# A change to a kernel

A Trainium2 kernel in raw Bass. Each change is traced through the code before it is run; then its result is given, and at the end why.

## The inputs

From the reference program:

~~~python
D_MODEL = 1024
BATCH = 1
SEQ = 512
DEPTH = 2
HEAD_DIM = 64
N_HEADS = 16
DIL_WINDOWS = (128, 512, 2048)
DIL_RATES = (1, 4, 16)
N_DIL = 3
N_KV_HEADS = 2
CMP_STRIDE = 16
CMP_LEN = 32
CMP_HIDDEN = 128
SEL_BLOCK = 64
N_SELECT = 16
SLIDE_WINDOW = 512
D_FF = 2816
Q_BLOCK = 128
ROPE_THETA = 10000.0
EPS = 1e-6
DEPTH_2 = 1
D_MIX = D_MODEL
D_LRU = D_MIX // 2
D_CONV = D_MIX - D_LRU
LRU_HEADS = 8
LRU_HEAD_DIM = D_LRU // LRU_HEADS
LRU_CONV_WIDTH = 4
LRU_C = 8.0
LRU_A_MIN = 0.9
LRU_A_MAX = 0.999
CONV_GROUPS = 8
CONV_GROUP_DIM = D_CONV // CONV_GROUPS
CONF_KERNEL = 31
PEER_HEADS = 8
PEER_N_KEYS = 128
PEER_N_EXPERTS = PEER_N_KEYS ** 2
PEER_D_QUERY = 256
PEER_HALF = PEER_D_QUERY // 2
PEER_TOPK = 16
PEER_BLOCK = 128
_drawn_inputs = setup_inputs
def setup_inputs(seed=0):
    out = dict(first_inputs(seed))
    for name, value in second_inputs(seed + 1).items():
        if name != "x":
            out[name + "_2"] = value
    return out
def setup_inputs(seed=0):
    import zlib
    import numpy as np
    out = dict(_drawn_inputs(seed))
    spreads = {}
    factors = {'a_q_gain': 6.881,
     'a_k_gain': 7.149,
     'kv_norm_g': 4.644,
     'kv_k_gain': 8.0,
     'b_q_gain': 8.0,
     'lru_b_rg_2': 36.591,
     'lru_b_ig_2': 7.661,
     'conf_norm_g_2': 13.964,
     'conf_norm_b_2': 15.289,
     'beta_lru_2': 17.473,
     'beta_conv_2': 18.682,
     'ffn_norm_g_2': 15.642,
     'final_norm_g_2': 8.694,
     'mix_norm_g_2': 2.744}
    for name, (base, spread) in spreads.items():
        noise = np.random.default_rng([zlib.crc32(name.encode()), seed]).standard_normal(out[name].shape)
        drawn = base * np.exp(spread * noise) if base else spread * noise
        out[name] = __import__('jax').numpy.asarray(drawn.astype(out[name].dtype))
    for name, factor in factors.items():
        out[name] = (out[name] * factor).astype(out[name].dtype)
    return out
~~~

## The kernel

This version passes the check below. Parts that the changes do not touch are left out, as marked.

~~~python
import concourse.bass as bass
import numpy as np
from concourse import mybir
from contextlib import ExitStack
F32 = mybir.dt.float32
F32R = mybir.dt.float32r
BF16 = mybir.dt.bfloat16
U32 = mybir.dt.uint32
ALU = mybir.AluOpType
ACT = mybir.ActivationFunctionType
AX = mybir.AxisListType
P = 128
T = 512
D = 1024
KT = D // P
DFF = 2816
FT = DFF // P
HD = 64
NH = 16
NEG = -1.0e30
EPS = 1e-6
SLAB = 2048
NB = T // P
# ... lines 24 to 39 left out
def scratch(k, ctx, name, shape, dt=F32):
    k.made += 1
    return ctx.enter_context(k.nc.sbuf_tensor(f"{name}_{k.made}", shape, dt))
def signals(k, ctx, prefix, names):
    made = {n: ctx.enter_context(k.nc.semaphore(prefix + n)) for n in names}
    ctx.callback(lambda: [k.nc.gpsimd.sem_clear(sem) for sem in made.values()])
    return made
# ... lines 47 to 93 left out
class Ada:
    def __init__(self, k, ctx, base, ring=ADA_RING):
# ... lines 96 to 116 left out
        k, ve = self.k, self.k.nc.vector
# ... lines 118 to 122 left out
        k, ve = self.k, self.k.nc.vector
# ... lines 124 to 128 left out
    def gains(self, groups):
        k, ve = self.k, self.k.nc.vector
# ... lines 131 to 145 left out
def stage_init(k, d):
    nc = k.nc
    with ExitStack() as ctx:
        par_in, const, ones = signals(k, ctx, "init_", ("par_in", "const", "ones")).values()
        ada = Ada(k, ctx, 0, 2 * KT)
        ring = scratch(k, ctx, "norm_ring", [P, 2, T])
        blk = ctx.enter_context(nc.Block(no_gpsimd_drain=True))
        @blk.sync
        def _(sp):
            sp.dma_start(k.h[:], d["x"]).then_inc(const, 16)
            sp.dma_start(k.cols[:], d["cols"]).then_inc(par_in, 16)
            sp.dma_start(k.ident[:], d["ident"]).then_inc(const, 16)
            sp.wait_ge(const, 32)
            sp.sem_inc(k.n["h"], KT)
            sp.wait_ge(k.init_in[11], 16)
            load_slab(k, sp, 0, 0)
            load_slab(k, sp, 0, 1)
        @blk.gpsimd
        def _(gp):
            ada.load_c(gp, d)
            for m in range(2 * KT):
                ada.load(gp, d, 0, m)
        @blk.scalar
        def _(act):
            ada.silu_c(act)
            for t in range(KT):
                norm_square(k, act, t, t, ring)
            norm_warm(k, act)
            norm_std(k, act)
            split_hi(k, 0, 0)
        @blk.tensor
        def _(pe):
            pe.sem_inc(k.slab_used, 2)
            pe.wait_ge(ones, 1)
            for t in range(KT):
                norm_sum(k, pe, t, ring)
        @blk.vector
        def _(ve):
            ve.sem_inc(k.raw_free, 2)
            ada.credit(ve)
            nc.vector.memset(k.ones[:], 1.0).then_inc(ones, 1)
            ve.wait_ge(ada.s["c"], 1)
            for m in range(2 * KT):
                ada.add(0, m)
                if m == KT:
                    ve.wait_ge(par_in, 16)
                    ada.columns(0, 0)
                if m == 12:
                    norm_rinv(k, ve)
            ada.columns(0, 1)
            ada.gains(2)
            split_lo(k, 0, 0)
# ... lines 198 to 218 left out
        last = k.nc.tensor.matmul(bank(k, SUM_BANK, 1, b), total[:, b * P:(b + 1) * P], k.ones[:, 0:1],
                                  start=b == 0, stop=b == NB - 1)
# ... lines 221 to 224 left out
        last = k.nc.tensor.matmul(bank(k, SUM_BANK, 1, b), ring[:, n % 2, b * P:(b + 1) * P], k.ones[:, 0:1],
                                  start=n == 0 and b == 0, stop=n == KT - 1 and b == NB - 1)
    last.then_inc(k.n["summed"], 1)
def norm_warm(k, act):
    k.nc.scalar.activation(k.r4[:, 2, 0:1], k.ident[:, 0:1], ACT.Sqrt)
# ... lines 230 to 233 left out
    V = k.nc.vector
# ... lines 235 to 241 left out
        last = k.nc.tensor.matmul(bank(k, rb, P, b * P), k.r4[:, 1, b:b + 1].to_broadcast([P, P]), k.ident[:],
                                  start=True, stop=True)
# ... lines 244 to 251 left out
def norm_low(k, ve, stage, gain, shift, rb, permuted=False, between=None):
    V = k.nc.vector
    ve.wait_ge(k.n["r"], k.heads + 1)
    def scaled(t):
        if t > 1:
            ve.wait_ge(k.n["lo"], KT * k.heads + t - 1)
        src, r, dst = k.h[:, t, :], bank(k, rb), stage[:, t % 2, :]
        if permuted:
            src = src.rearrange("p (m r) -> p r m", r=4)
            r = r.rearrange("p (m r) -> p r m", r=4)
            dst = dst.rearrange("p (r m) -> p r m", r=4)
        V.scalar_tensor_tensor(dst, src, gain[:, t:t + 1], r, ALU.mult, ALU.mult).then_inc(k.n["scaled"], 1)
# ... lines 264 to 282 left out
        last = mm(out, k.whi[:, slot, c:c + P], k.xl[:, t, :], start=False, stop=t == KT - 1)
# ... lines 284 to 293 left out
        last = mm(out, k.xl[:, t, r * P:(r + 1) * P], k.whi[:, slot, c:c + n], start=False, stop=t == KT - 1)
    return last
def stage_ffn(k, name, norm, gate, d=None, ada_base=None):
# ... lines 297 to 311 left out
        blk = ctx.enter_context(nc.Block(no_gpsimd_drain=True))
# ... lines 313 to 319 left out
        def _(sp):
            two_step(sp, n_in + n_out, lambda i, c: load_slab(k, sp, i, c), f + 2)
        if ada:
            @blk.gpsimd
            def _(gp):
                ada.load_c(gp, d)
                with gp.Fori(0, 3) as i:
                    for m in range(2 * KT):
                        ada.load(gp, d, i, m)
        @blk.scalar
        def _(act):
            def up(i, c, it):
                act.wait_ge(k.slab_used, 2 * i + f + c + 3)
                act.wait_ge(hid_lo, 2 * i + c + 1)
                nc.scalar.activation(sil[:, c % 2, :], bank(k, c % 2), ACT.Silu).then_inc(silu_ready, 1)
                act.wait_ge(prod_ready, 2 * i + c + 3)
                nc.scalar.activation(hh[:, bass.ds(2 * i + c, 1), :], sil[:, c % 2:c % 2 + 1, :],
                                     ACT.Copy).then_inc(hid_hi, 1)
                split_hi(k, i, f + c + 2)
            norm_high(k, act, sil, norm[1], lambda: split_hi(k, 0, f + 1))
            if ada:
                ada.silu_c(act)
            up_steps(act, up)
            two_step(act, n_out - 1, lambda i, c: split_hi(k, i, c), f + n_in + 2)
            norm_warm(k, act)
            for n, m in enumerate(LAST):
                norm_square(k, act, n, m, sil, total)
            norm_std(k, act)
# ... lines 348 to 433 left out
def bank(k, b, n=T, at=0):
    return k.ps[:, b * T + at:b * T + at + n]
def heads(ap, n=8):
    return ap.rearrange("p (h d) -> p h d", h=n)
def over_heads(ap, n=8):
    return ap.unsqueeze(1).to_broadcast([P, n, ap.shape[1]])
# ... lines 440 to 443 left out
def stage_project_dilated(k, d, hf, norm, qkT, vt, vw, mask):
    nc = k.nc
    f = FIRST["qkv"] + 18 * hf
    with ExitStack() as ctx:
        def sb(name, shape, dt=F32):
            return scratch(k, ctx, name, shape, dt)
# ... lines 450 to 454 left out
        rope, gains = sb("dp_rope", [P, NB, 2, HD]), sb("dp_gains", [P, 6, HD])
        tab = sb("dp_tab", [P, NB, 2, HD])
        s = signals(k, ctx, "dp_", ("const", "proj", "sq", "var", "std", "chain", "freed", "roped", "rot", "tr", "trc", "tab", "kept"))
        blk = ctx.enter_context(nc.Block(no_gpsimd_drain=True))
# ... lines 459 to 464 left out
        def _(sp):
            sp.dma_start(rope[:], d["rope_perm"]).then_inc(s["const"], 16)
            sp.dma_start(gains[:], d["gains"][:, 0:6, :]).then_inc(s["const"], 16)
            if hf == 0:
                sp.dma_start(k.h_dram, k.h[:].rearrange("p k t -> p (k t)")).then_inc(s["kept"], 16)
                sp.dma_start(mask[:], d["mask_dil"]).then_inc(s["kept"], 16)
            two_step(sp, 18, lambda i, c: load_slab(k, sp, i, c), f + 2)
            if hf == 0:
                sp.wait_ge(s["kept"], 32)
        @blk.gpsimd
        def _(gp):
            gp.wait_ge(s["freed"], 16)
            gp.dma_start(k.v_dram.rearrange("r m n -> m r n"), vt[:, 0, :, :]).then_inc(k.v_in, 16)
            gp.wait_ge(k.v_in, 208 * hf + 16)
            for n, (first, _, _) in enumerate(WINDOWS):
                for r in range(NB):
                    gp.dma_start(vw[HD * (r % 2):HD * (r % 2) + HD, n, r // 2, :], k.v_dram[r, first:first + 64, :]).then_inc(k.v_in, 16)
            gp.wait_ge(k.v_in, 208 * hf + 208)
        @blk.tensor
        def _(pe):
            pe.sem_inc(s["tr"], 4)
# ... lines 486 to 525 left out
        def _(act):
            act.sem_inc(s["trc"], 4)
            if hf == 0:
                norm_high(k, act, rot, norm[1])
            with act.Fori(0, 3) as g:
                for c in range(3):
                    split_hi(k, 3 * g, f + 2 * c + 1)
                    if c > 0:
                        for r in range(NB):
                            act.wait_ge(s["tr"], 8 * g + 4 * (c - 1) + r + 5)
                            dst = qkT[:, c - 1, bass.ds(g, 1), :, r * P:(r + 1) * P].rearrange("p a h m -> p (a h) m")
# ... lines 537 to 596 left out
def stage_attend_dilated(k, d, hf, qkT, vt, vw, mask):
    nc = k.nc
    U = 4 * NB
    with ExitStack() as ctx:
        def sb(name, shape, dt=F32):
            return scratch(k, ctx, name, shape, dt)
# ... lines 603 to 606 left out
        kept = k.h[:].rearrange("p k t -> p (k t)").bitcast(F32R).rearrange("p (a k t) -> p a k t", a=2, k=4)
        s = signals(k, ctx, "da_", ("s", "maxed", "neg", "exp", "w", "scaled", "tr", "copied", "pv", "pv0", "high", "o", "back"))
        blk = ctx.enter_context(nc.Block(no_gpsimd_drain=True))
# ... lines 610 to 618 left out
        def _(sp):
            if hf == 1:
                for a, x in ((0, k.xh), (1, k.xl)):
                    sp.dma_start(x[:, 0:4, :].rearrange("p k t -> p (k t)").bitcast(F32),
                                 k.h[:, 4 * a:4 * a + 4, :].rearrange("p k t -> p (k t)")).then_inc(s["back"], 16)
                sp.wait_ge(s["back"], 32)
        @blk.tensor
        def _(pe):
            def scores(u):
# ... lines 628 to 630 left out
                for i in range(4):
                    for h2 in range(2):
                        at = score_bank(u, h2) * T
                        first = max(0, 32 * i - 32)
                        keys = qkT[rows(h2), 1, 0, p, :].rearrange("p (r m) -> p r m", r=NB)[:, :, first:first + 64]
# ... lines 636 to 690 left out
        def _(act):
            A = nc.scalar.activation
            def exps(u, h2):
                act.wait_ge(s["neg"], 2 * u + h2 + 1)
                A(sm[:, u % 3, h2, :], sm[:, u % 3, h2, :], ACT.Exp, scale=HD ** -0.5, bias=ng[:, u % 3, h2:h2 + 1],
                  accum_out=den[:, u % 3, h2:h2 + 1]).then_inc(s["exp"], 1)
            def copies(u, h2):
                p, rq = divmod(u, NB)
                act.wait_ge(s["tr"], 2 * u + h2 + 1)
                if rq == 0 and p:
                    act.wait_ge(s["pv0"], 2 * p - 1 + h2)
                if u > 1:
                    act.wait_ge(s["pv"], 2 * u - 2)
                to = NB + rq % 2
                A(pt[:, h2, rq:to + 1:to - rq, :, :], bank(k, 4 + h2).rearrange("p (a j m) -> p a j m", a=2, j=2), ACT.Copy)\
                    .then_inc(s["copied"], 1)
            def high(p):
                act.wait_ge(s["pv0"], 2 * p + 2)
                A(out_hi(p), bank(k, 6 + p % 2), ACT.Copy).then_inc(s["high"], 1)
            for h2 in range(2):
                exps(0, h2)
            for u in range(U):
                for h2 in range(2):
                    if u + 1 < U:
                        exps(u + 1, h2)
                    if u % NB == 0 and u and h2 == 0:
                        high(u // NB - 1)
                    copies(u, h2)
            high(U // NB - 1)
        @blk.vector
        def _(ve):
# ... lines 722 to 731 left out
                V.tensor_scalar(ng[:, u % 3, h2:h2 + 1], mx[:, u % 3, h2:h2 + 1], -HD ** -0.5, None, ALU.mult).then_inc(s["neg"], 1)
            def scaled(u, h2):
# ... lines 734 to 765 left out
        blk = ctx.enter_context(nc.Block(no_gpsimd_drain=True))
        o = k.h[:].rearrange("p k t -> p (k t)").rearrange("p (r n) -> p r n", r=NB)
        @blk.sync
        def _(sp):
            if attention:
                sp.wait_ge(s["tr"], KT)
            if attention or saved:
                sp.dma_start(k.h[:].rearrange("p k t -> p (k t)"), k.h_dram).then_inc(s["h_back"], 16)
            for c in range(4):
                load_slab(k, sp, 0, f + 2 + c)
# ... lines 776 to 803 left out
        def _(act):
            for kt in range(KT if attention else 0):
                act.wait_ge(s["tr"], kt + 1)
                nc.scalar.activation(k.xh[:, kt, :], bank(k, kt), ACT.Copy).then_inc(s["hi"], 1)
            for kt in range(0 if lru is None else 4):
                act.wait_ge(s["scaled"], kt + 1)
                nc.scalar.activation(k.xh[:, kt, :], lru[:, kt, :], ACT.Copy).then_inc(s["hi"], 1)
            norm_warm(k, act)
            for c in range(4):
                split_hi(k, 0, f + 1 + c)
                for m in range(2 * c - 2, 2 * c) if c else ():
                    norm_square(k, act, m, m, ring, total)
            for m in range(KT - 2, KT):
                norm_square(k, act, m, m, ring, total)
            norm_std(k, act)
# ... lines 819 to 871 left out
def stage_shared_kv(k, d, mod):
    nc = k.nc
    f = FIRST["wkv"]
    NC = 31
    with ExitStack() as ctx:
        def sb(name, shape, dt=F32):
            return scratch(k, ctx, name, shape, dt)
# ... lines 879 to 883 left out
        rope, gains = sb("kv_rope", [P, NB, 2, HD]), sb("kv_gains", [P, 3, HD])
        sq, t, a, b, rot = (sb("kv_" + n, [P, NB, 2, HD]) for n in ("sq", "t", "a", "b", "rot"))
        st = sb("kv_st", [P, 2, 8])
        kT, vn = sb("nsa_kT", [HD, 2, 2, T]), sb("nsa_v", [P, 2, NB, P])
# ... lines 888 to 890 left out
        blk = ctx.enter_context(nc.Block(no_gpsimd_drain=True))
# ... lines 892 to 895 left out
        def _(sp):
            for dst, src in ((w1[:], d["phi_w1"]), (w2[:], d["phi_w2"]), (pos[:], d["cmp_pos"]),
                             (rope[:], d["rope_nat"]), (gains[:], d["gains"][:, 7:10, :])):
                sp.dma_start(dst, src).then_inc(s["const"], 16)
            for c in range(3):
                load_slab(k, sp, 0, f + 2 + c)
            sp.wait_ge(s["freed"], 2)
            sp.dma_start(k.kv_dram["vn"], vn[:]).then_inc(s["kept"], 16)
            sp.wait_ge(s["kt"], 4)
            sp.dma_start(k.kv_dram["kT"], kT[:]).then_inc(s["kept"], 16)
            sp.wait_ge(s["vc"], 1)
            sp.dma_start(k.kv_dram["vc"], vc[:]).then_inc(s["kept"], 16)
            sp.wait_ge(s["kc"], 1)
            sp.dma_start(k.kv_dram["kcT"], kcT[:]).then_inc(s["kept"], 16)
            sp.wait_ge(s["kept"], 64)
# ... lines 911 to 956 left out
        def _(act):
            norm_high(k, act, ct, mod[1], lambda: split_hi(k, 0, f + 1))
            act.wait_ge(k.slab_used, f + 3)
            nc.scalar.activation(ct[:], k.ps[:, 4 * T:6 * T].rearrange("p (i t) -> p i t", i=2),
                                 ACT.Copy).then_inc(s["ct"], 1)
            split_hi(k, 0, f + 2)
            for c in (1, 2):
# ... lines 964 to 968 left out
                if c == 1:
                    act.wait_ge(s["ph1"], 1)
                    for i in range(2):
                        nc.scalar.activation(hid[:, 2 * i:2 * i + 2, :].rearrange("p h c -> p (h c)"),
                                             bank(k, 6, 2 * NC, i * 64), ACT.Silu).then_inc(s["hid"], 1)
                act.wait_ge(s["tr"], c)
# ... lines 975 to 980 left out
            nc.scalar.activation(sq[0:NC, 0], k2, ACT.Square).then_inc(s["sq"], 1)
            act.wait_ge(s["var"], 3)
            nc.scalar.activation(st[0:NC, 0, 0:2], st[0:NC, 0, 0:2], ACT.Sqrt).then_inc(s["std"], 1)
            act.wait_ge(s["trc"], 1)
            nc.scalar.activation(kcT[:], k.ps[0:HD, 6 * T:6 * T + 64].rearrange("p (h c) -> p h c", h=2)[:, :, 0:NC],
                                 ACT.Copy).then_inc(s["kc"], 1)
        @blk.vector
        def _(ve):
            V = nc.vector
            norm_low(k, ve, ct, mod[0], mod[1], SUM_BANK, between=lambda: split_lo(k, 0, f + 1))
            ve.wait_ge(s["const"], 80)
            ve.wait_ge(s["ct"], 1)
            blocks = ct[:].rearrange("p i (c l) -> p i l c", l=16)
            for i in range(2):
                for part in range(2):
                    for odd in range(2):
                        for h in range(2):
                            src = slice(HD * h, HD * h + HD)
# ... lines 999 to 1004 left out
            def norm(c, rows, squares, source, dest, stat, gain):
# ... lines 1006 to 1020 left out
            for c in (1, 2):
                norm(c, P, sq[:].rearrange("p r h d -> p (r h) d"),
                     tok(0, P).rearrange("p r (h d) -> p r h d", h=2), t[:], (st[:, 0, :], st[:, 1, :]),
                     over_heads(gains[:, c, :]))
# ... lines 1025 to 1027 left out
                V.tensor_tensor(a[:], t[:], both(rope[:, :, 0, :]), ALU.mult)
                V.tensor_tensor(b[:, :, :, 0:32], t[:, :, :, 32:64], both(rope[:, :, 1, 0:32]), ALU.mult)
                V.tensor_tensor(b[:, :, :, 32:64], t[:, :, :, 0:32], both(rope[:, :, 1, 32:64]), ALU.mult)\
                    .then_inc(s["mul"], 1)
                ve.wait_ge(s["mul"], c)
                if c == 2:
                    ve.wait_ge(s["tr"], 1)
                V.tensor_tensor(rot[:], a[:], b[:], ALU.add).then_inc(s["rot"], 1)
                if c == 1:
                    split_lo(k, 0, f + 3)
            norm(3, NC, sq[0:NC, 0], k2, t[0:NC, 0], (st[0:NC, 0, 0:2], st[0:NC, 1, 0:2]),
# ... lines 1039 to 1045 stand in the diff
        def sb(name, shape, dt=F32):
# ... lines 1047 to 1069 stand in the diff
            sp.dma_start(blocks[:, :, 0, :], k.kv_dram["vn"].rearrange("p i b (v d) -> p (i b v) d", d=HD)).then_inc(s["kept"], 16)
            for h in range(2):
                sp.dma_start(vcb[32 * h:32 * h + 31, :, HD * h:HD * h + HD], k.kv_dram["vc"]).then_inc(s["kept"], 16)
            for c in range(1, 4):
                load_slab(k, sp, 0, f + 2 + c)
            sp.dma_start(k.h_dram, k.h[:].rearrange("p k t -> p (k t)")).then_inc(s["kept"], 16)
            sp.wait_ge(s["keys_lo"], 1)
# ... lines 1077 to 1094 stand in the diff
                        for pair in range(4):
                            last = nc.tensor.transpose(bank(k, 4 + n % 4, P, pair * P),
                                                       q[:, r, i, pair * P:(pair + 1) * P], k.ident[:])
                        last.then_inc(s["tr"], 1)
            norm_spread(k, pe, SUM_BANK)
            for c in range(2):
                for part in range(2):
                    slab_ready(k, 0, f + 2 * c + part)
                    early = c == 0 and part == 0
                    for j in range(4 if early else 0):
                        last = mm3_tile_moving(k, pe, j, [bank(k, r) for r in range(NB)], f % 2, j * T, T)
# ... lines 1106 to 1111 stand in the diff
                                norm_tile(k, pe, kt)
                            last = mm3_moving(k, bank(k, r), k.xh[:, kt, r * P:(r + 1) * P],
# ... lines 1114 to 1118 left out
                    if part == 1 and c == 0:
                        pe.wait_ge(s["wgl"], 1)
                        out = k.ps[0:48, 4 * T:5 * T]
                        for kt in range(KT):
                            nc.tensor.matmul(out, wgh[:, kt, :], k.xh[:, kt, :], start=kt == 0, stop=False)
                            nc.tensor.matmul(out, wgh[:, kt, :], k.xl[:, kt, :], start=False, stop=False)
                            last = nc.tensor.matmul(out, wgl[:, kt, :], k.xh[:, kt, :], start=False, stop=kt == KT - 1)
                        last.then_inc(s["gates"], 1)
                    if part == 0 and c == 1:
                        pe.wait_ge(s["gT"], 1)
                        for r in range(NB):
                            last = nc.tensor.transpose(bank(k, 5, 48, 64 * r), gT[:, r * P:(r + 1) * P], k.ident[0:48, 0:48])
                        last.then_inc(s["gtr"], 1)
                        pe.wait_ge(s["gcopy"], 1)
                        transposes(0)
# ... lines 1134 to 1177 stand in the diff
                .then_inc(s["tab"], 1)
            for c in range(2):
                if c == 1:
                    split_lo(k, 0, f + 2 * c + 1)
                split_lo(k, 0, f + 2 * c + 2)
# ... lines 1183 to 1189 stand in the diff
                    n = 4 * c + r
                    raw = heads(bank(k, r))
                    ve.wait_ge(s["sq"], n + 1)
                    V.tensor_reduce(ss[:, r, 8 * c:8 * c + 8], heads(sq[:]), AX.X, ALU.add).then_inc(s["red"], 1)
                    if n:
# ... lines 1195 to 1201 stand in the diff
                    V.tensor_tensor(q[:, r, 1, :], a[:], b[:], ALU.add).then_inc(s["q"], 1)
            ve.wait_ge(s["red"], 8)
            V.tensor_scalar(ss[:], ss[:], 1.0 / HD, EPS, ALU.mult, ALU.add).then_inc(s["var"], 1)
            ve.wait_ge(s["std"], 1)
# ... lines 1206 to 1228 stand in the diff
        def head(g):
            return 2 * (g // 4) + g % 2, g % 4 // 2
        def span(b):
            return b * (b + 1) // 2 * P, (b + 1) * P
        def item(g, b):
            return 17 * (g // 4) + 4 * (g % 4) + b + (g % 4 > 2)
        def item_c(p):
            return 17 * p + 12
# ... lines 1237 to 1241 left out
        WIDTH = (T, T, 2 * P)
        def pt_at(g, c, at, n):
# ... lines 1244 to 1270 stand in the diff
                for part in range(2):
                    last = nc.tensor.matmul(bank(k, u % 2, n), qs[:, h % 4, 1, b * P:(b + 1) * P], kk[:, part, at:at + n],
                                            start=part == 0, stop=part == 1)
# ... lines 1274 to 1280 stand in the diff
                    for h2 in range(2):
                        for part in range(2):
                            last = nc.tensor.matmul(bank(k, u % 2, NC, (2 * b + h2) * NC),
                                                    qs[:, (2 * p + h2) % 4, 0, b * P:(b + 1) * P], kc[:, part, at:at + NC],
# ... lines 1285 to 1290 left out
            def turn(g, c):
                if c == 0:
                    pe.wait_ge(s["scaled"], g + 1)
                    pe.wait_ge(s["scaled3"], g + 1)
                to = room(chunk(g, c))
                for kb, at in CHUNKS[c]:
                    for b in range(kb, NB):
                        src = span(b)[0] + kb * P
                        last = nc.tensor.transpose(bank(k, to, P, at + (b - kb) * P), sm[:, g % 4, src:src + P], k.ident[:])
                last.then_inc(s["tr"], 1)
            def turn_c(p):
                pe.wait_ge(s["cscaled"], p + 1)
                to = room(chunk_c(p))
                for b in range(NB):
                    last = nc.tensor.transpose(k.ps[0:2 * NC, to * T + b * P:to * T + (b + 1) * P],
                                               smc[:, p % 2, b, :, :].rearrange("p h n -> p (h n)"), k.ident[:])
                last.then_inc(s["tr"], 1)
# ... lines 1308 to 1321 left out
            def values_c(p):
                pe.wait_ge(s["copied"], chunk_c(p) + 1)
                nc.tensor.matmul(bank(k, 6 + p % 2), vcb[:, p // 4, :], ptc[:, p % 2, :], start=False, stop=False)\
# ... lines 1325 to 1352 left out
                if g % 4 == 2 and ahead:
                    scores_c((g + 4) // 4)
# ... lines 1355 to 1362 stand in the diff
                    act.wait_ge(s["neg"], g + 1)
                A(sm[:, g % 4, at:at + n], sm[:, g % 4, at:at + n], ACT.Exp, scale=rs[:, b, head(g)[0]:head(g)[0] + 1], bias=ng[:, g % 4, b:b + 1],
                  accum_out=den[:, g % 4, b:b + 1]).then_inc(s["exp"], 1)
# ... lines 1366 to 1369 left out
            def scale_last(g):
                at, n = span(3)
                act.wait_ge(s["w"], g + 1)
                A(sm[:, g % 4, at:at + n], sm[:, g % 4, at:at + n], ACT.Copy, scale=w[:, g % 2, 3:4]).then_inc(s["scaled3"], 1)
            def copy(g, c):
                n = chunk(g, c)
                act.wait_ge(s["tr"], n + 1)
                if g > 2:
                    act.wait_ge(s[("pv0", "pv1", "pv2")[c]], (g - 3) // 2 + 1)
                A(pt_at(g, c, 0, WIDTH[c]), bank(k, 2 + n % 4, WIDTH[c]), ACT.Copy).then_inc(s["copied"], 1)
            def copy_c(p):
                n = chunk_c(p)
                act.wait_ge(s["tr"], n + 1)
                if p > 1:
                    act.wait_ge(s["pvc"], p - 1)
                A(ptc[:, p % 2, :], k.ps[0:2 * NC, (2 + n % 4) * T:(3 + n % 4) * T], ACT.Copy).then_inc(s["copied"], 1)
            def out_high(p):
                act.wait_ge(s["pvc"], p + 1)
                act.wait_ge(s["pv2"], 2 * p + 2)
                A(k.xh[:, p, :], bank(k, 6 + p % 2), ACT.Copy).then_inc(s["xh"], 1)
# ... lines 1390 to 1408 left out
        def _(ve):
            V = nc.vector
            def maximum(g, b):
                u = item(g, b)
                at, n = span(b)
                ve.wait_ge(s["s"], u + 1)
                if b == 0 and g > 3:
                    ve.wait_ge(s["tr"], chunk(g - 4, 2) + 1)
                V.tensor_tensor_reduce(out=sm[:, g % 4, at:at + n], in0=bank(k, u % 2, n), in1=causal[:, T - n:T], scale=1.0,
                                       scalar=-3e38, op0=ALU.add, op1=ALU.max, accum_out=mx[:, g % 4, b:b + 1])\
                    .then_inc(s["maxed"], 1)
            def negative(g):
                ve.wait_ge(s["maxed"], item(g, 3) + 1)
                V.scalar_tensor_tensor(ng[:, g % 4, :], mx[:, g % 4, :], -1.0, rs[:, :, head(g)[0]], ALU.mult, ALU.mult)\
                    .then_inc(s["neg"], 1)
            def weights(g):
                h, i = head(g)
                ve.wait_ge(s["exp"], 4 * g + 4)
                if g > 1:
                    ve.wait_ge(s["scaled3"], g - 1)
                V.reciprocal(rd[:, g % 2, :], den[:, g % 4, :]).then_inc(s["rden"], 1)
                ve.wait_ge(s["rden"], g + 1)
                V.tensor_tensor(w[:, g % 2, :], rd[:, g % 2, :], gates[:, :, NH * (1 + i) + h], ALU.mult).then_inc(s["w"], 1)
            def scale(g, b):
# ... lines 1433 to 1435 left out
                last = V.tensor_scalar(sm[:, g % 4, at:at + n], sm[:, g % 4, at:at + n], w[:, g % 2, b:b + 1], None, ALU.mult)
                if b == 2:
# ... lines 1438 to 1444 stand in the diff
                u = item_c(p)
                c = smc[:, p % 2]
                groups = c.rearrange("p b h n -> p (b h) n")
                ve.wait_ge(s["s"], u + 1)
                if p > 1:
                    ve.wait_ge(s["tr"], chunk_c(p - 2) + 1)
                V.tensor_tensor(c, bank(k, u % 2, 2 * NB * NC).rearrange("p (b h n) -> p b h n", b=NB, h=2),
                                mcmp[:].unsqueeze(2).to_broadcast([P, NB, 2, NC]), ALU.add).then_inc(s["maxed"], 1)
                ve.wait_ge(s["maxed"], u + 1)
# ... lines 1454 to 1458 left out
                V.tensor_tensor(groups, groups, flat.unsqueeze(2).to_broadcast([P, 2 * NB, NC]), ALU.subtract)\
                    .then_inc(s["cshift"], 1)
                ve.wait_ge(s["cshift"], p + 1)
                V.tensor_tensor(c, c, rs[:, :, 2 * p:2 * p + 2].unsqueeze(3).to_broadcast([P, NB, 2, NC]), ALU.mult)\
                    .then_inc(s["cneg"], 1)
            def scaled_c(p):
# ... lines 1465 to 1475 left out
                V.tensor_tensor(wc[:], rc[:], gates[:, :, 2 * p:2 * p + 2], ALU.mult).then_inc(s["cw"], 1)
                ve.wait_ge(s["cw"], p + 1)
                V.tensor_tensor(groups, groups, wc[:].rearrange("p b h -> p (b h)").unsqueeze(2)
                                .to_broadcast([P, 2 * NB, NC]), ALU.mult).then_inc(s["cscaled"], 1)
# ... lines 1480 to 1487 stand in the diff
                    weights(g + 2)
                if compressed:
                    if scaling:
                        scale(g + 2, 0)
                        scale(g + 2, 1)
# ... lines 1493 to 1496 left out
                if scaling and not compressed:
                    scale(g + 2, 0)
                    scale(g + 2, 1)
                if ahead:
                    maximum(g + 4, 2)
                if scaling:
                    scale(g + 2, 2)
                if g == -4:
                    staged(1)
                elif g % 2 and (g + 7) // 2 < NH:
                    staged((g + 7) // 2)
# ... lines 1508 to 1515 left out
def stage_nsa(k, d, norm, gate):
    nc = k.nc
    with ExitStack() as ctx:
        qT = scratch(k, ctx, "nsa_qT", [P, 2, 8, T])
        kk = scratch(k, ctx, "nsa_k", [P, 2, 2 * 2 * T], F32R)
        kc = scratch(k, ctx, "nsa_kc", [P, 2, 2 * 32], F32R)
        vz = scratch(k, ctx, "nsa_v", [P, 17 * P])
# ... lines 1523 to 1530 stand in the diff
EARLY = (8, 20, 28)
VE_TAPS = [(tap, t) for tap in range(TAPS) for t in range(3) if t < 2 or tap < TAPS - BY_PE]
# ... lines 1533 to 1537 left out
    V = k.nc.vector
# ... lines 1539 to 1547 left out
    V = k.nc.vector
# ... lines 1549 to 1567 left out
    V = k.nc.vector
# ... lines 1569 to 1576 left out
def stage_mixer_in(k, d, norm, z, glu, acc, diag, xc, ls, consts, mx):
    nc = k.nc
    f = FIRST["win"]
    with ExitStack() as ctx:
        sig = scratch(k, ctx, "mi_sig", [P, 4, T])
        s = signals(k, ctx, "mi_", ("read", "sig", "pad", "glu"))
        blk = ctx.enter_context(nc.Block(no_gpsimd_drain=True))
        @blk.sync
        def _(sp):
            two_step(sp, 8, lambda i, c: load_slab(k, sp, i, c), f + 2)
            for dst, name in consts:
                sp.dma_start(dst[:], d[name]).then_inc(mx["const"], 16)
        @blk.tensor
        def _(pe):
            def step(i, c, first=False):
                slab_ready(k, i, f + c)
                pe.wait_ge(s["read"], 2 * i + c + 1)
                for kt in range(KT if first else 0):
                    last = mm3_tile(k, pe, kt, [bank(k, 2 * (c % 2)), bank(k, 2 * (c % 2) + 1)], (f + c) % 2,
                                    [kt * 256, kt * 256 + P])
                for half in range(0 if first else 2):
                    for kt in range(KT):
                        last = mm3(k, bank(k, 2 * (c % 2) + half), (f + c) % 2, kt * 256 + half * P, k.xh[:, kt, :],
                                   k.xl[:, kt, :], kt == 0, kt == KT - 1)
                last.then_inc(k.slab_used, 1)
            norm_spread(k, pe, SUM_BANK)
            step(0, 0, True)
            step(0, 1)
            two_step(pe, 6, step, 2)
# ... lines 1606 to 1675 left out
def stage_branches(k, z, y, glu, acc, diag, xc, wgt, gones, rows, sel, ls, mx):
    nc = k.nc
    with ExitStack() as ctx:
# ... lines 1679 to 1691 left out
        blk = ctx.enter_context(nc.Block(no_gpsimd_drain=True))
# ... lines 1693 to 1817 left out
        def _(ve):
# ... lines 1819 to 1847 left out
            def scaled(t):
# ... lines 1849 to 1930 left out
def stage_peer(k, d, norm, out):
# ... lines 1932 to 1935 left out
    with ExitStack() as ctx:
        def into(stack):
            return lambda name, shape, dt=F32: scratch(k, stack, name, shape, dt)
        sb = into(ctx)
# ... lines 1940 to 1949 left out
        with ExitStack() as part:
            sb = into(part)
            keys = sb("pr_keys", [P, 16, P])
# ... lines 1953 to 1981 left out
        blk = ctx.enter_context(nc.Block(no_gpsimd_drain=True))
# ... lines 1983 to 2080 left out
        def query(pe, i, c, n):
            slab_ready(k, i, n)
            first = isinstance(i, int)
# ... lines 2084 to 2118 left out
        def values(pe, h, j, first=False, final=False):
# ... lines 2120 to 2189 left out
        def _(act):
# ... lines 2191 to 2219 left out
            def gates_out(i, q):
# ... lines 2221 to 2223 left out
                dst = g[:, q // 8, :, 4 * (q % 8):4 * (q % 8) + 4].rearrange("p i t -> p t i")
# ... lines 2225 to 2536 left out
def constants(np):
# ... lines 2538 to 2541 left out
    rope = np.stack([np.concatenate([c, c], 1), np.concatenate([-s, s], 1)], 1)
# ... lines 2543 to 2552 left out
    return dict(
        rope_perm=rope.reshape(P, 4, 2, HD), rope_nat=rope.reshape(NB, P, 2, HD).transpose(1, 0, 2, 3),
        mask_dil=np.concatenate([band, np.broadcast_to(np.concatenate([rate4, rate16], 1)[:, None], (P, NB, 256))], 2),
        mask_causal=np.concatenate([np.zeros((P, 384)), rate4], 1),
        mask_cmp=np.where((ends[None, None, :] <= t[:, :, None]) & (np.arange(32) < 31), 0.0, NEG),
# ... lines 2558 to 2562 left out
def lru_blocks(np, a):
    w = np.zeros((P, 2, 2, 4, P), np.float32)
    for j, name in enumerate(("lru_w_rg_2", "lru_w_ig_2")):
        src = np.asarray(a[name], np.float32)[0].reshape(2, 4, 2, HD, HD)
# ... lines 2567 to 2569 left out
def more_layouts(np, a):
    f = np.float32
    gains = np.concatenate([a["a_q_gain"][0], a["a_k_gain"][0], a["b_q_gain"], a["kv_k_gain"]], 0).astype(f)
    out = constants(np)
    out.update(
        gains=np.broadcast_to(gains[None], (P, 10, HD)),
        keys=np.asarray(a["peer_sub_keys_2"], f).reshape(16, P, P).transpose(2, 0, 1),
        lru_w=lru_blocks(np, a),
        w_gate=np.asarray(a["b_w_qg"][0][:, 1024:], f).reshape(KT, P, 48).transpose(1, 0, 2),
# ... lines 2579 to 2587 left out
def build(nc, d, out):
# ... lines 2589 to 2591 left out
    with ExitStack() as ctx:
        def sb(name, shape, dt=F32):
            return ctx.enter_context(nc.sbuf_tensor(name, shape, dt))
# ... lines 2595 to 2605 left out
        k.raw = sb("raw", [P, 2, SLAB])
        k.whi = sb("w_hi", [P, 2, SLAB], F32R)
        k.wlo = sb("w_lo", [P, 2, SLAB], F32R)
        k.ps = ctx.enter_context(nc.psum_tensor("ps", [P, 8 * T], F32))
# ... lines 2610 to 2622 left out
        k.kv_dram = {n: nc.dram_tensor(f"{n}_dram", shape, F32).ap() for n, shape in (
# ... lines 2624 to 2707 left out
~~~

## The check

Each version is built for the chip and then run in the instruction-level simulator with its race detector on. The run must end, and the outputs must be finite and agree with the reference within bounds. A version can fail by a data race, a semaphore race, a deadlock, NaN or inf, wrong values, a read of memory that it has not written, or a refusal by the build. The simulator fills memory that was never written with NaN and refuses most reads of bytes that still belong to an earlier tile.

## Change 1, to the kernel above

~~~diff
--- before.py
+++ after.py
@@ -1039,7 +1039,9 @@
                  gains[0:NC, 0, :].unsqueeze(1).to_broadcast([NC, 2, HD]))
             V.tensor_copy(vc[:].rearrange("p h d -> p (h d)"), k.ps[0:NC, 7 * T + P:7 * T + 2 * P]).then_inc(s["vc"], 1)
     k.heads += 1
-def stage_project_nsa(k, d, norm, qT, gates, rs, kk, kc, vz, vcb):
+def own_rows(h):
+    return slice(HD * (h % 2), HD * (h % 2) + HD), slice(HD - HD * (h % 2), P - HD * (h % 2))
+def stage_project_nsa(k, d, norm, qT, gates, rs, kk, kc, vz, vcb, qs, causal, mcmp):
     nc = k.nc
     f = FIRST["wq"]
     with ExitStack() as ctx:
@@ -1047,23 +1049,28 @@
             return scratch(k, ctx, name, shape, dt)
         sq, a, b = (sb("nq_" + n, [P, T]) for n in ("sq", "a", "b"))
         q = sb("nq_q", [P, NB, 2, T])
-        gT = sb("nq_gT", [48, T])
         rope, tab = sb("nq_rope", [P, NB, 2, HD]), sb("nq_tab", [P, NB, 2, HD])
-        wg, wgh, wgl = sb("nq_wg", [P, KT, 48]), sb("nq_wgh", [P, KT, 48], F32R), sb("nq_wgl", [P, KT, 48], F32R)
-        gains = sb("nq_gains", [P, 1, HD])
+        gT = rope[0:48].rearrange("p r a n -> p (r a n)")
+        wgh, wgl = sb("nq_wgh", [P, KT, 48], F32R), sb("nq_wgl", [P, KT, 48], F32R)
+        wg = q[:, 3, 0, 0:KT * 48].rearrange("p (k n) -> p k n", k=KT)
+        gains, gain_row = sb("nq_gains", [P, 1, HD]), sb("nq_gcol", [P, 8])
         ss = sb("nq_ss", [P, NB, NH])
-        kT, kcp = sb("nq_kT", [HD, 2, 2, T]), sb("nq_kcp", [HD, 2, 32])
+        kT, kcp = q[0:HD, 1:3, :, :], sb("nq_kcp", [HD, 2, 32])
         s = signals(k, ctx, "nq_", ("zero", "keys", "keys_hi", "keys_lo", "const", "proj", "sq", "red", "var", "std", "freed", "mul",
-              "q", "tr", "trc", "tab", "wgh", "wgl", "gates", "gT", "gtr", "gcopy", "kept"))
+              "q", "q0", "tr", "trc", "tab", "wgh", "wgl", "gates", "gT", "gtr", "gcopy", "kept", "masks", "qhi0", "qhi"))
         blk = ctx.enter_context(nc.Block(no_gpsimd_drain=True))
         def wait_proj(eng, c, r):
             eng.wait_ge(*((s["proj"], 3 * c + r + 1) if r < 3 else (k.slab_used, f + 2 * c + 4)))
         @blk.sync
         def _(sp):
-            for dst, src in ((rope[:], d["rope_nat"]), (gains[:], d["gains"][:, 6:7, :]), (wg[:], d["w_gate"])):
+            for dst, src in ((rope[:], d["rope_nat"]), (gains[:], d["gains"][:, 6:7, :]), (wg, d["w_gate"])):
                 sp.dma_start(dst, src).then_inc(s["const"], 16)
             load_slab(k, sp, 0, f + 2)
-            sp.dma_start(kT[:], k.kv_dram["kT"]).then_inc(s["keys"], 16)
+            for h in range(2):
+                sp.dma_start(gain_row[HD * h:HD * h + HD, 0:1], d["gains"][0:1, 6, :].rearrange("a d -> d a")).then_inc(s["const"], 16)
+            sp.dma_start(causal[:], d["mask_causal"]).then_inc(s["masks"], 16)
+            sp.dma_start(mcmp[:], d["mask_cmp"]).then_inc(s["masks"], 16)
+            sp.dma_start(kT, k.kv_dram["kT"]).then_inc(s["keys"], 16)
             sp.wait_ge(s["zero"], 4)
             sp.dma_start(kcp[:, :, 0:31], k.kv_dram["kcT"]).then_inc(s["keys"], 16)
             blocks = vz[:, HD:HD + 16 * P].rearrange("p (n a d) -> p n a d", a=2, d=HD)
@@ -1077,18 +1084,26 @@
             sp.dma_start(kk[HD:P].bitcast(F32), kk[0:HD].bitcast(F32)).then_inc(s["kept"], 16)
             sp.dma_start(kc[HD:P].bitcast(F32), kc[0:HD].bitcast(F32)).then_inc(s["kept"], 16)
             sp.wait_ge(s["kept"], 96)
+            sp.wait_ge(s["masks"], 32)
         @blk.gpsimd
         def _(gp):
             nc.gpsimd.memset(kcp[:], 0.0).then_inc(s["zero"], 1)
             nc.gpsimd.memset(vcb[:], 0.0).then_inc(s["zero"], 1)
             nc.gpsimd.memset(vz[:, 0:16 * P].rearrange("p (n a d) -> p n a d", a=2, d=HD)[:, :, 0, :], 0.0).then_inc(s["zero"], 1)
             nc.gpsimd.memset(vz[:, 16 * P:16 * P + HD], 0.0).then_inc(s["zero"], 1)
+            gp.wait_ge(s["trc"], 8)
+            for h in range(1, 4):
+                own, _ = own_rows(h)
+                nc.gpsimd.tensor_copy(qs[own, h, :, :], qT[own, :, h // 2, :]).then_inc(s["qhi"], 1)
+            gp.wait_ge(s["qhi"], 3)
         @blk.tensor
         def _(pe):
             def transposes(c):
                 for r in range(NB):
-                    pe.wait_ge(s["q"], 4 * c + r + 1)
+                    pe.wait_ge(s["q0"], 4 * c + r + 1)
                     for i in range(2):
+                        if i:
+                            pe.wait_ge(s["q"], 4 * c + r + 1)
                         n = 8 * c + 2 * r + i
                         if n >= 4:
                             pe.wait_ge(s["trc"], n - 3)
@@ -1106,6 +1121,7 @@
                     for r in range(NB):
                         if part == 0 and c == 1:
                             pe.wait_ge(s["freed"], r + 1)
+                            pe.wait_ge(s["q0"], r + 1)
                         for j in range(0 if early else 4):
                             kt = 4 * part + j
                             if c == 0 and r == 0:
@@ -1134,44 +1150,55 @@
             transposes(1)
         @blk.scalar
         def _(act):
-            def copies(c):
-                for n in range(8 * c, 8 * c + 8):
-                    r, i = divmod(n - 8 * c, 2)
+            def copies(first, last):
+                for n in range(first, last):
+                    c, (r, i) = n // 8, divmod(n % 8, 2)
                     act.wait_ge(s["tr"], n + 1)
                     nc.scalar.activation(qT[:, i, 4 * c:4 * c + 4, r * P:(r + 1) * P], heads(bank(k, 4 + n % 4), 4),
-                                         ACT.Copy).then_inc(s["trc"], 1)
+                                         ACT.Copy, scale=1.0 if i else gain_row[:, 0:1]).then_inc(s["trc"], 1)
             norm_high(k, act, q[:, 0], norm[1], lambda: split_hi(k, 0, f + 1))
-            act.wait_ge(s["const"], 48)
-            nc.scalar.activation(wgh[:], wg[:], ACT.Copy).then_inc(s["wgh"], 1)
+            act.wait_ge(s["const"], 80)
+            nc.scalar.activation(wgh[:], wg, ACT.Copy).then_inc(s["wgh"], 1)
             for c in range(2):
                 if c == 1:
                     act.wait_ge(s["gates"], 1)
-                    nc.scalar.activation(gT[:], k.ps[0:48, 4 * T:5 * T], ACT.Sigmoid).then_inc(s["gT"], 1)
+                    act.wait_ge(s["tab"], 1)
+                    nc.scalar.activation(gT, k.ps[0:48, 4 * T:5 * T], ACT.Sigmoid).then_inc(s["gT"], 1)
                     split_hi(k, 0, f + 2 * c + 1)
                     act.wait_ge(s["gtr"], 1)
                     nc.scalar.activation(gates[:, :, 0:48], bank(k, 5, 4 * 64).rearrange("p (r n) -> p r n", r=NB)[:, :, 0:48],
                                          ACT.Copy).then_inc(s["gcopy"], 1)
-                    copies(0)
+                    copies(0, 8)
+                    own, _ = own_rows(0)
+                    act.wait_ge(s["trc"], 8)
+                    nc.scalar.activation(qs[own, 0, :, :], qT[own, :, 0, :], ACT.Copy).then_inc(s["qhi0"], 1)
                 split_hi(k, 0, f + 2 * c + 2)
                 if c == 0:
                     act.wait_ge(s["keys"], 32)
                     nc.scalar.activation(kc[0:HD, 0, :], kcp[:].rearrange("p v n -> p (v n)"), ACT.Copy)
-                    nc.scalar.activation(kk[0:HD, 0, :], kT[:].rearrange("p b v t -> p (b v t)"), ACT.Copy).then_inc(s["keys_hi"], 1)
+                    nc.scalar.activation(kk[0:HD, 0, :], kT.rearrange("p b v t -> p (b v t)"), ACT.Copy).then_inc(s["keys_hi"], 1)
                 for r in range(NB):
                     n = 4 * c + r
                     wait_proj(act, c, r)
                     if n:
                         act.wait_ge(s["red"], n)
                     nc.scalar.activation(sq[:], bank(k, r), ACT.Square).then_inc(s["sq"], 1)
+                    if c == 1:
+                        act.wait_ge(s["tr"], 2 * r + 1)
+                    elif r == 0:
+                        act.wait_ge(s["keys_lo"], 1)
+                    nc.scalar.activation(q[:, r, 0, :], bank(k, r), ACT.Copy).then_inc(s["q0"], 1)
+            norm_warm(k, act)
+            copies(8, 14)
             act.wait_ge(s["var"], 1)
             nc.scalar.activation(rs[:], ss[:], ACT.Sqrt).then_inc(s["std"], 1)
-            copies(1)
+            copies(14, 16)
         @blk.vector
         def _(ve):
             V = nc.vector
             norm_low(k, ve, q[:, 0], norm[0], norm[1], SUM_BANK, between=lambda: split_lo(k, 0, f + 1))
             ve.wait_ge(s["wgh"], 1)
-            V.tensor_tensor(wgl[:], wg[:], wgh[:].bitcast(F32), ALU.subtract).then_inc(s["wgl"], 1)
+            V.tensor_tensor(wgl[:], wg, wgh[:].bitcast(F32), ALU.subtract).then_inc(s["wgl"], 1)
             V.tensor_tensor(tab[:, :, 0, :], rope[:, :, 0, :], gains[:].to_broadcast([P, NB, HD]), ALU.mult)
             V.tensor_tensor(tab[:, :, 1, 0:32], rope[:, :, 1, 0:32], gains[:, :, 32:64].to_broadcast([P, NB, 32]), ALU.mult)
             V.tensor_tensor(tab[:, :, 1, 32:64], rope[:, :, 1, 32:64], gains[:, :, 0:32].to_broadcast([P, NB, 32]), ALU.mult)\
@@ -1183,7 +1210,7 @@
                 if c == 0:
                     ve.wait_ge(s["keys_hi"], 1)
                     V.tensor_tensor(kc[0:HD, 1, :], kcp[:].rearrange("p v n -> p (v n)"), kc[0:HD, 0, :].bitcast(F32), ALU.subtract)
-                    V.tensor_tensor(kk[0:HD, 1, :], kT[:].rearrange("p b v t -> p (b v t)"), kk[0:HD, 0, :].bitcast(F32),
+                    V.tensor_tensor(kk[0:HD, 1, :], kT.rearrange("p b v t -> p (b v t)"), kk[0:HD, 0, :].bitcast(F32),
                                     ALU.subtract).then_inc(s["keys_lo"], 1)
                     ve.wait_ge(s["tab"], 1)
                 for r in range(NB):
@@ -1195,7 +1222,6 @@
                         ve.wait_ge(s["q"], n)
                     if c == 1:
                         ve.wait_ge(s["tr"], 2 * r + 2)
-                    V.tensor_tensor(heads(q[:, r, 0, :]), raw, over_heads(gains[:, 0, :]), ALU.mult)
                     rope_mul(V, raw, heads(a[:]), heads(b[:]), tab[:, r, 0, :], tab[:, r, 1, :]).then_inc(s["mul"], 1)
                     ve.wait_ge(s["mul"], n + 1)
                     ve.sem_inc(s["freed"], 1)
@@ -1206,23 +1232,24 @@
             V.reciprocal(ss[:], rs[:]).then_inc(s["var"], 1)
             ve.wait_ge(s["var"], 2)
             V.tensor_scalar(rs[:], ss[:], HD ** -0.5, None, ALU.mult)
+            own, other = own_rows(0)
+            ve.wait_ge(s["qhi0"], 1)
+            V.tensor_tensor(qs[other, 0, :, :], qT[own, :, 0, :], qs[own, 0, :, :].bitcast(F32), ALU.subtract)
     k.heads += 1
-def stage_attend_nsa(k, d, qT, gates, rs, kk, kc, vz, vcb):
+def stage_attend_nsa(k, d, qT, gates, rs, kk, kc, vz, vcb, qs, causal, mcmp):
     nc = k.nc
     NC, G, PAIRS = 32, 2 * NH, NH // 2
     with ExitStack() as ctx:
         def sb(name, shape, dt=F32):
             return scratch(k, ctx, name, shape, dt)
-        qs = sb("na_q", [P, 4, 2, T], F32R)
         sm = sb("na_sm", [P, 4, 10 * P])
         smc = sb("na_smc", [P, 2, NB, 2, NC])
         ptc = sb("na_ptc", [2 * NC, 2, T])
-        causal, mcmp = sb("na_causal", [P, T]), sb("na_cmp", [P, NB, NC])
         mx, ng, den = sb("na_mx", [P, 4, NB]), sb("na_ng", [P, 4, NB]), sb("na_den", [P, 4, NB])
         rd, w = sb("na_rd", [P, 2, NB]), sb("na_w", [P, 2, NB])
         mc, dc, rc, wc = (sb("na_" + n, [P, NB, 2]) for n in ("mc", "dc", "rc", "wc"))
         pt = k.h[:].rearrange("p k t -> p (k t)")
-        s = signals(k, ctx, "na_", ("const", "qhi0", "qhi", "staged", "s", "maxed", "neg", "exp", "rden", "w", "scaled", "scaled3", "cshift",
+        s = signals(k, ctx, "na_", ("qhi", "staged", "s", "maxed", "neg", "exp", "rden", "w", "scaled", "scaled3", "cshift",
                                     "tr", "copied", "pv0", "pv1", "pv2", "pvc", "cmax", "cclamp", "cneg", "cexp", "csum", "cden", "crd", "cw",
                                     "cscaled", "xh", "o"))
         blk = ctx.enter_context(nc.Block(no_gpsimd_drain=True))
@@ -1244,27 +1271,22 @@
             at += (g % 3) * 10 * P + c * T
             return pt[:, at:at + n]
         def queries(h):
-            own, other = slice(HD * (h % 2), HD * (h % 2) + HD), slice(HD - HD * (h % 2), P - HD * (h % 2))
+            own, other = own_rows(h)
             return own, other, qT[own, :, h // 2, :]
-        @blk.sync
-        def _(sp):
-            sp.dma_start(causal[:], d["mask_causal"]).then_inc(s["const"], 16)
-            sp.dma_start(mcmp[:], d["mask_cmp"]).then_inc(s["const"], 16)
         @blk.gpsimd
         def _(gp):
-            for h in range(1, NH):
+            for h in range(4, NH):
                 own, _, src = queries(h)
-                if h >= 4:
-                    gp.wait_ge(s["s"], item(4 * ((h - 4) // 2) + 2 + h % 2, 3) + 1)
-                    gp.wait_ge(s["s"], item_c((h - 4) // 2) + 1)
+                gp.wait_ge(s["s"], item(4 * ((h - 4) // 2) + 2 + h % 2, 3) + 1)
+                gp.wait_ge(s["s"], item_c((h - 4) // 2) + 1)
                 nc.gpsimd.tensor_copy(qs[own, h % 4, :, :], src).then_inc(s["qhi"], 1)
         @blk.tensor
         def _(pe):
             def scores(g, b):
                 h, i = head(g)
                 u = item(g, b)
-                if b == 0 and i == 0:
-                    pe.wait_ge(s["staged"], h + 1)
+                if b == 0 and i == 0 and h > 0:
+                    pe.wait_ge(s["staged"], h)
                 if u > 1:
                     pe.wait_ge(s["maxed"], u - 1)
                 n, at = (b + 1) * P, (2 * i + h // 8) * T
@@ -1274,7 +1296,7 @@
                 last.then_inc(s["s"], 1)
             def scores_c(p):
                 u = item_c(p)
-                pe.wait_ge(s["staged"], 2 * p + 2)
+                pe.wait_ge(s["staged"], 2 * p + 1)
                 pe.wait_ge(s["maxed"], u - 1)
                 at = p // 4 * NC
                 for b in range(NB):
@@ -1355,8 +1377,6 @@
         @blk.scalar
         def _(act):
             A = nc.scalar.activation
-            own, _, src = queries(0)
-            A(qs[own, 0, :, :], src, ACT.Copy).then_inc(s["qhi0"], 1)
             def exps(g, b):
                 at, n = span(b)
                 if b == 0:
@@ -1438,7 +1458,8 @@
                     last.then_inc(s["scaled"], 1)
             def staged(h):
                 own, other, src = queries(h)
-                ve.wait_ge(*((s["qhi"], h) if h else (s["qhi0"], 1)))
+                if h > 3:
+                    ve.wait_ge(s["qhi"], h - 3)
                 V.tensor_tensor(qs[other, h % 4, :, :], src, qs[own, h % 4, :, :].bitcast(F32), ALU.subtract)\
                     .then_inc(s["staged"], 1)
             def shifted_c(p):
@@ -1480,8 +1501,6 @@
             def out_low(p):
                 ve.wait_ge(s["xh"], p + 1)
                 V.tensor_tensor(k.xl[:, p, :], bank(k, 6 + p % 2), k.xh[:, p, :].bitcast(F32), ALU.subtract).then_inc(s["o"], 1)
-            staged(0)
-            ve.wait_ge(s["const"], 32)
             for g in range(-4, G):
                 scaling, ahead, compressed = 0 <= g + 2 < G, g + 4 < G, g % 4 == 3 and g + 1 < G
                 if scaling:
@@ -1523,8 +1542,10 @@
         vcb = scratch(k, ctx, "nsa_vc", [64, 2, P])
         gates = scratch(k, ctx, "nsa_gates", [P, NB, 64])
         rs = scratch(k, ctx, "nsa_rs", [P, NB, NH])
-        stage_project_nsa(k, d, norm, qT, gates, rs, kk, kc, vz, vcb)
-        stage_attend_nsa(k, d, qT, gates, rs, kk, kc, vz, vcb)
+        qs = scratch(k, ctx, "nsa_q", [P, 4, 2, T], F32R)
+        causal, mcmp = scratch(k, ctx, "nsa_causal", [P, T]), scratch(k, ctx, "nsa_cmp", [P, NB, 32])
+        stage_project_nsa(k, d, norm, qT, gates, rs, kk, kc, vz, vcb, qs, causal, mcmp)
+        stage_attend_nsa(k, d, qT, gates, rs, kk, kc, vz, vcb, qs, causal, mcmp)
     stage_out_projection(k, "bwo", gate, attention=False, saved=True)
 TAPS, MARGIN = 31, 15
 BY_PE = 12
~~~

### Trace

1. Hunks, in order.
- `own_rows` is new, and `stage_project_nsa` also takes qs, causal, mcmp.
- gT becomes a view of rope, wg a view of `q[:,3,0,0:384]`, kT a view of `q[0:HD,1:3]`. `gain_row` is new, with semaphores q0, masks, qhi0, qhi.
- SP adds two gain_row loads on const and two mask loads on masks.
- GpSimd stages heads 1 to 3 into qs.
- PE waits on q0 before i=0 transposes, and before rewriting banks 0-3.
- ACT copies raw q into `q[:,r,0,:]`, applies the gain in `copies`, stages head 0, and splits `copies` into 8-14 and 14-16 around Sqrt.
- DVE drops the gained q write and adds the low half of head 0.
- Attention loses the const loads, `staged(0)`, qhi0 and heads 0 to 3 on GpSimd; counts shift.
- qs and the masks move to `stage_nsa`.

2. Is gT over rope safe? rope is [P,4,2,64], so `rope[0:48]` flattens to [48,512], the old shape. rope's readers are the three `tab` products, the third of which increments tab. ACT runs `act.wait_ge(s["tab"], 1)` before the Sigmoid write. The DVE queue is strict FIFO, so the two earlier readers precede the third. rope_mul reads tab, not rope. The rope load is counted in const, which ACT has already awaited. The alias holds.

3. Is wg over `q[:,3,0]` safe? Norm staging uses only `q[:,0]`, so the load lands on bytes that nobody else writes early. Readers are ACT (wgh) and DVE (wgl, after wgh). The next writer is ACT at c=0, r=3. At r=0 ACT already did `act.wait_ge(s["keys_lo"], 1)`, and DVE issues wgl before the op that increments keys_lo. Closed by that wait.

4. kT over `q[0:64,1:3,:,:]` is [64,2,2,512], contiguous per partition, so `(b v t)` groups to 2048. Readers are ACT's keys_hi copy and DVE's keys_lo subtraction. ACT writes `q[:,1,0]` after keys_lo. DVE writes `q[:,1,1]` after its own subtraction and after keys_hi. The staging slot `q[:,0,0]` is overwritten at r=0, also after keys_lo, which follows norm_low on DVE and norm_high on ACT.

5. Const count: rope, gains, wg and two gain_row pieces give 5 × 16 = 80, as awaited. DVE reads rope after wgh, which follows that wait. Can 80 be blocked by `load_slab(k, sp, 0, f + 2)` standing before the gain loads? That slab uses the raw slot of slab f. Here ACT begins splitting at f+1 and norm_high precedes the wait, so f was split earlier. The body of load_slab is left out, but the printed order shows no circle. gain_row's source [1,64] viewed as [64,1] matches `gain_row[64h:64h+64,0:1]`, so both halves of column 0 are written before `copies` reads them.

6. Gain arithmetic: after the transpose, partition = 64·(head parity) + d, and gain_row holds gain[d] on both halves. `c, (r, i) = n // 8, divmod(n % 8, 2)`: n=0 gives (0,0,0), n=9 gives (1,0,1), n=15 gives (1,3,1). i=0 is gained; i=1 keeps scale 1.0 because tab carries the gain. `ss` comes from raw squares, unaffected. Per-partition scale on a Copy is a legal ACTIVATE operand.

7. q0 handshakes. c=0: ACT increments 1..4. PE at c=1, part 0 needs freed r+1 and q0 r+1, both made in c=0. `transposes(0)` needs q0 up to 4 and q up to 4. c=1: ACT overwrites `q[:,r,0]` after tr ≥ 2r+1, which is transpose n=2r; r=0 needs 1 and r=3 needs 7. ACT has by then seen tr 8 in `copies(0, 8)`. DVE needs tr 2r+2 for `q[:,r,1]`. `transposes(1)` needs q0 5..8, all made before ACT enters `copies(8, 14)`. n=15 needs trc 12. ACT then awaits var, which DVE gives after red 8 without depending on trc. No cycle appears.

8. Does PE touch a bank that ACT still reads? Bank r at c=1 is guarded by q0 r+1; the banks' next use lies beyond the block. But ACT's new `bank(k, r)` copy and DVE's `rope_mul(V, raw, ...)` read the same bank, and both need only the Square to be done. DVE has no q0 wait. The Trainium skill's PSUM page says ACT and DVE reads of one bank × quadrant at the same time collide on silicon, reads against reads included. This is a genuine hardware hazard. Both accesses are reads, however, so memory contents are the same in either order; whether the check counts such a pair is not shown. This stays open as a risk.

9. Head staging. GpSimd awaits trc 8, so `qT[:, i, 0:4]` is complete; heads 1, 2, 3 read pair index 0, 1, 1. Destination and source are [64,2,512] on the same rows, in SBUF. Later copies write pairs 4:8. ACT stages head 0 with its own `act.wait_ge(s["trc"], 8)`. DVE awaits qhi0, then subtracts with both inputs at partition 0 and output at 64. GpSimd ends on qhi 3, and SP ends on masks 32. The writes are finished before attention.

10. Attention counts. `staged(1)` at g=-4, then g=-3 gives 2, g=-1 gives 3, g=1 gives 4, g=23 gives 15. staged(h) is increment number h, so PE's wait h for h>0 fits, and `2 * p + 1` covers heads 2p and 2p+1: p=0 needs 1, p=7 needs 15. GpSimd's head 4 is qhi 1, matching `h - 3`; head 15 is 12. Slot reuse keeps both s waits. Head 0's first score needs nothing pending. No const or qhi0 user remains in the printed lines.

11. norm_warm writes `k.r4[:, 2, 0:1]`; the printed spread reads row 1. It runs on ACT, as in the other stages.

12. Space per partition in the project stage: stage_nsa 60672 + 16384 + 2048 + 512 = 79616; project scratch 6144 + 16384 + 4096 + 3072 + 256 + 32 + 256 + 256 = 30496; total 110112. Raw, whi and wlo take 49152, and h, xh and xl by their use another 49152, giving 208416 of about 212,800. That leaves about 4,400 bytes for ident (512) and the small tensors. Their declarations are left out, so the sum cannot be finished. The old attention peak was about 106700, so growth at this peak is about 3.4 KB. This is a moderate risk of a build refusal.

13. Weighing: every semaphore count and alias closes. Two doubts remain: space within a few KiB, and the ACT/DVE read pair on one bank. Neither is shown to fail. The riskiest new access is ACT's write over the aliased kT and wg bytes, closed by `act.wait_ge(s["keys_lo"], 1)`. The forecast is a pass.

Verdict before the run: it passes the check (chance of passing: 77 in 100).

### Result

The version failed with a data race.

~~~text
PsumBankConflict: PSUM bank conflict (core 0): Activation READ(ps) and the earlier DVE READ(ps) both use PSUM bank 0, partitions 0-31, and nothing orders them: the earlier instruction is DVE instruction #1461 and engine Activation is only synchronized with DVE instructions through #1457.
Prior Instruction I-12369 : DVE TensorTensor out=[dt.float32@nq_b_81_set+32:[[512, 128], [64, 8], [1, 32]]] in=[dt.float32@ps_set:[[4096, 128], [64, 8], [1, 32]], dt.float32@nq_tab_84_set+96:[[512, 128], [0, 8], [1, 32]]] op=AluOpType.mult  update:S[nq_mul]++1
Current Instruction I-12238 : ACT Activation wait:S[nq_keys_lo]>=1 out=[dt.float32@nq_q_82_set:[[4096, 128], [1, 512]]] in=[dt.float32@ps_set:[[4096, 128], [1, 512]], 0, 1, 0] func=ActivationFunctionType.Copy  update:S[nq_q0]++1
~~~

## Trying a fix

Step 8 found this pair: ACT's `nq_q0` copy and DVE's `rope_mul` product (#1461) both read PSUM bank 0. `nq_keys_lo` orders ACT only through #1457. DVE needs a wait on `q0` n + 1; that count already exists, and ACT needs no new wait.

~~~diff
--- before.py
+++ after.py
@@ -1223,4 +1223,5 @@
                     if c == 1:
                         ve.wait_ge(s["tr"], 2 * r + 2)
+                    ve.wait_ge(s["q0"], n + 1)
                     rope_mul(V, raw, heads(a[:]), heads(b[:]), tab[:, r, 0, :], tab[:, r, 1, :]).then_inc(s["mul"], 1)
                     ve.wait_ge(s["mul"], n + 1)
~~~

For each of the eight banks' turns, DVE now starts its products after ACT's copy of that bank. ACT's copy n needs only `keys_lo`, `red` n or transposes of the first half, all made before DVE's new wait n + 1, so no circle forms. ACT then moves to another bank. No memory is added. The remaining risk is a second fault that the conflict hid, in the aliases over `q` or the head staging. Chance of passing: 87 in 100.

The patched version passed the check.

The pass confirms the missing order, and the patch cures the fault; the patched version was not run on a chip. "ACT's copy n needs only" leaves out `wait_proj(act, c, r)`, which also precedes the copy, though it closes no circle. The bodies of `rope_mul` and of the slab helpers are left out, so the product's bank read rests on the message, and the absence of a circle through those helpers rests on the run. Given up is any overlap of that copy with the rope products on its bank; DVE's reduction may still run beside it. An ACT wait on `mul` before the copy would order the pair too.

## Why change 1 failed

The rule comes from the message and from the Trainium skill's PSUM page: two engines on one bank and quadrant must be ordered, reads against reads included.

The kernel before the change read each projection bank on ACT in the Square alone, and `ve.wait_ge(s["sq"], n + 1)` protected it. The fault can also show on a chip if the reads overlap: status 1004 and mostly wrong data for the readers.

The trace in hindsight. Step 8 reached the exact pair, then left it open because "whether the check counts such a pair is not shown". The page it cites says that reads against reads collide, and the check runs a race detector, so the finding should have decided the verdict.

The step's comfort that "memory contents are the same in either order" is also beside the point: the page measured wrong data for readers that collide. Step 13 repeats the error with "Neither is shown to fail", although step 8 had already found the order missing. It also names the write over the kT and wg bytes as the riskiest new access, when the unordered bank read was.

Step 7 traced q0 only towards PE and tr. It never asked what sq promises once the Copy follows the Square. Its claim that DVE gives var "without depending on trc" is too wide: the c=1 loop awaits tr up to 8, and transpose n=7 needs trc 4. Only the copies from 8 on are not needed, so no circle follows. Step 1 has a small slip that decides nothing: attention's GpSimd loop loses heads 1 to 3, while head 0 was staged by ACT.

Step 12's sums recount correctly to 110112 and 208416 bytes. The space doubt did not come true: the patched version leaves every allocation alone and passes.

To carry over. When a change gives one engine another access to a PSUM bank that a second engine also uses, check that a semaphore orders that access against the other engine's accesses to the same bank and quadrant, in either direction, and treat an unordered pair as a fault even if both are reads.
